# A change to a kernel

A Trainium2 kernel in raw Bass. Each change is traced through the code before it is run; then its result is given, and at the end why.

## The inputs

From the reference program:

~~~python
D_MODEL = 1024
BATCH = 1
SEQ = 256
DEPTH = 2
DEC_BATCH = 8
DEC_SEQ = 4
PAST_LEN = 256
PAGE_SIZE = 128
SSD_EXPAND = 2
D_INNER = SSD_EXPAND * D_MODEL
SSD_HEAD_DIM = 64
SSD_HEADS = D_INNER // SSD_HEAD_DIM
SSD_GROUPS = 8
SSD_HPG = SSD_HEADS // SSD_GROUPS
D_STATE = 128
CONV_WIDTH = 4
CONV_DIM = D_INNER + 2 * SSD_GROUPS * D_STATE
SSD_CHUNK = 128
ATTN_HEAD_DIM = 64
HEADS_PER_GROUP = 4
WINDOWS = (128, 512, 2048)
DILATIONS = (1, 4, 16)
N_DIL_GROUPS = 3
ATTN_HEADS = N_DIL_GROUPS * HEADS_PER_GROUP
ATTN_WIDTH = ATTN_HEADS * ATTN_HEAD_DIM
ATTN_OUT_WIDTH = HEADS_PER_GROUP * ATTN_HEAD_DIM
ATTN_BLOCK = 128
ATTN_SCALE = ATTN_HEAD_DIM ** -0.5
REL_BUCKETS = 32
REL_MAX_DIST = 2048
D_FF = 2816
FFN_RES = 0.5
NORM_EPS = 1e-6
IN_SIZES = (D_INNER, CONV_DIM, SSD_HEADS, ATTN_WIDTH, ATTN_WIDTH, ATTN_WIDTH, D_MODEL, D_MODEL)
IN_WIDTH = D_INNER + CONV_DIM + SSD_HEADS + 3 * ATTN_WIDTH + 2 * D_MODEL
kernel_name = 'hybrid_ssd_dilated_attn_decoder'
~~~

The reference program's inputs, by name, type and shape:

~~~text
x_prompt: float32 [1, 256, 1024]
x_sample: float32 [8, 4, 1024]
cache_kv_w128: float32 [2, 8, 128, 2, 4, 64]
cache_kv_w512: float32 [2, 8, 256, 2, 4, 64]
cache_kv_w2048: float32 [2, 8, 256, 2, 4, 64]
state_conv: float32 [2, 8, 3, 4096]
state_ssm: float32 [2, 8, 32, 64, 128]
rel_bias: float32 [32, 12]
ffn1_norm: float32 [2, 1024]
ffn1_w13: float32 [2, 1024, 5632]
ffn1_w2: float32 [2, 2816, 1024]
mix_norm: float32 [2, 1024]
w_in: float32 [2, 1024, 10528]
conv_w: float32 [2, 4, 4096]
conv_b: float32 [2, 4096]
dt_bias: float32 [2, 32]
a_log: float32 [2, 32]
d_skip: float32 [2, 32]
ssd_norm: float32 [2, 2048]
w_ssd_out: float32 [2, 2048, 1024]
w_attn_out: float32 [2, 256, 1024]
w_o: float32 [2, 1024, 1024]
ffn2_norm: float32 [2, 1024]
ffn2_w13: float32 [2, 1024, 5632]
ffn2_w2: float32 [2, 2816, 1024]
final_norm: float32 [1024]
~~~

## The kernel

This version passes the check below. Parts that the changes do not touch are left out, as marked.

~~~python
from contextlib import ExitStack
import numpy as np
import concourse.bass as bass
from concourse import mybir
F32 = mybir.dt.float32
F32R = mybir.dt.float32r
ALU = mybir.AluOpType
ACT = mybir.ActivationFunctionType
AX = mybir.AxisListType
P = 128
D = 1024
KD = D // P
TP = 256
NB, NT = 8, 4
TS = NB * NT
T = TP + TS
FF = 2816
KF = FF // P
DI = 2048
KI = DI // P
CONV = 4096
KC = CONV // P
CW = 4
HEADS = 32
HD = 64
NS = 128
G = 8
HPG = 4
AW = 768
NG = 3
# ... lines 31 to 34 left out
MASKED = -1e30
C_Z = 0
C_XBC = DI
C_DT = C_XBC + CONV
# ... lines 39 to 43 left out
CONVED = PADDED - (CW - 1)
PITCH = 320
KEYS = (128, 256, 64)
OLD = sum(KEYS)
NEW = NG * TS
KV_BUFS = 4
W_LINE = 384
CS_W = TP + TS + NB
E_W = P + TS + NB
UNIT = 2048
PAIRS_W13, PAIRS_W2, PAIRS_QKV, PAIRS_XBC, PAIRS_SIDE, PAIRS_G = 11, 6, 5, 8, 6, 2
PAIRS_SO, PAIRS_AO, PAIRS_WO = 4, 1, 2
OFF_W = RUN * NT
M_W13A = 0
M_W2A = M_W13A + PAIRS_W13
M_QKV = M_W2A + PAIRS_W2
# ... lines 60 to 64 left out
M_WO = M_SO + PAIRS_SO
M_W13B = M_WO + PAIRS_WO
M_W2B = M_W13B + PAIRS_W13
PAIRS = M_W2B + PAIRS_W2
# ... lines 69 to 71 left out
R_W2A, R_AO, R_SO, R_WO, R_W2B = 0, 4, 8, 12, 16
ROWS = 20
# ... lines 74 to 86 left out
def constants():
# ... lines 88 to 111 left out
    hot = np.zeros((P, OLD + NEW), f)
    mask = np.full((P, OLD + NEW), MASKED, f)
# ... lines 114 to 116 left out
    col = 0
# ... lines 118 to 138 left out
class Signal:
    def __init__(self, sem, per, credit=0):
        self.sem, self.per, self.credit = sem, per, credit
    def at(self, layer, n):
        return layer * self.per + (n + self.credit)
def trunk(nc, x_prompt, x_sample, cache_kv_w128, cache_kv_w512, cache_kv_w2048, state_conv, state_ssm,
          rel_bias, ffn1_norm, ffn1_w13, ffn1_w2, mix_norm, w_in, conv_w, conv_b, dt_bias, a_log,
          d_skip, ssd_norm, w_ssd_out, w_attn_out, w_o, ffn2_norm, ffn2_w13, ffn2_w2, final_norm,
          c_square, c_small, c_pick, c_line, c_line_mask, c_hot, c_mask, c_delta,
# ... lines 148 to 153 stand in the diff
    decay_dram = nc.dram_tensor("decay_sums", (HEADS, CS_W), F32, kind="Internal").ap()
    SKEWED = P * (W_LINE + 1)
    skewed = nc.dram_tensor("bias_skewed", (NG * HPG, SKEWED), F32, kind="Internal").ap()
# ... lines 157 to 165 left out
    raw = [place(f"w_raw{s}", [P, UNIT]) for s in range(2)]
    w_hi = [place(f"w_hi{s}", [P, UNIT], F32R) for s in range(2)]
# ... lines 168 to 181 left out
    bias_s = place("bias_sample", [P, OLD + NEW])
# ... lines 183 to 189 left out
    vec_a = place("vec_a", [P, P])
    vec_b = place("vec_b", [80, P])
    conv_wt = place("conv_wt", [P, CW * KC])
    vecs = place("vecs", [P, 80])
# ... lines 194 to 197 left out
    eps = place("eps", [P, 1])
    warm = place("warm", [P, 1])
# ... lines 200 to 239 left out
    hot = rf("hot", [P, OLD + NEW])
    mask = rf("mask", [P, OLD + NEW])
# ... lines 242 to 273 left out
    h0 = [r(f"h0_{n}", [P, NB, NS]) for n in range(3)]
    h0_t = r("h0_t", [P, NB, P])
    sums = r("sums", [P, HPG, 2, P])
    e_sums = [r(f"e_sums{n}", [P, 2, E_W]) for n in range(2)]
# ... lines 278 to 291 left out
    h_end = r("h_end", [P, 2, NS])
    xdt_s = r("xdt_s", [P, 256])
# ... lines 294 to 300 stand in the diff
    y_rms = place("y_rms", [P, G, T], at=R2 + 4 * 4 * T)
    merged = place("merged", [P, KD, T], at=R2)
    print_free = 229344 - cursor[0]
    assert print_free > 24000
    ps = nc.alloc_psum_tensor("ps", [P, 8, 512], F32)
    with ExitStack() as ctx:
        def sem(name, per, credit=0):
            return Signal(ctx.enter_context(nc.semaphore(name)), per, credit)
# ... lines 309 to 316 left out
        lines_ready = sem("lines_ready", 0)
# ... lines 318 to 321 left out
        raw_in = [sem(f"raw_in{s}", 16 * PAIRS) for s in range(2)]
        hi_ready = [sem(f"hi_ready{s}", PAIRS) for s in range(2)]
        lo_ready = [sem(f"lo_ready{s}", PAIRS, 1) for s in range(2)]
        unit_done = [sem(f"unit_done{s}", PAIRS, 1) for s in range(2)]
        evac = [sem(f"evac{s}", EVACS, 1) for s in range(2)]
# ... lines 327 to 334 stand in the diff
        squares_added = sem("squares_added", 2)
# ... lines 336 to 341 left out
        a_ready = sem("a_ready", 2 * PAIRS_W13)
        b_taken = sem("b_taken", 2 * PAIRS_W13)
        silu_ready = sem("silu_ready", 2 * PAIRS_W13)
        h_ready = sem("h_ready", 2 * PAIRS_W13)
# ... lines 346 to 358 left out
        kv_out = sem("kv_out", 16 * 6)
# ... lines 360 to 393 left out
        ssd_turned = sem("ssd_turned", G)
        b_ready = sem("b_ready", G)
        sums_in = sem("sums_in", 64 * G)
        seg_ready = sem("seg_ready", G)
        four_ready = sem("four_ready", G)
        b_turned = sem("b_turned", G)
        dec_ready = sem("dec_ready", G)
        e_ready = sem("e_ready", G)
        xdt_ready = sem("xdt_ready", G)
        m_ready = sem("m_ready", G)
        h_mid_product = sem("h_mid_product", G)
        h_mid_ready = sem("h_mid_ready", G)
        y_product = sem("y_product", G)
# ... lines 407 to 419 stand in the diff
        silu_z_ready = sem("silu_z_ready", G)
        z_used = sem("z_used", G)
# ... lines 422 to 436 left out
        KV_BANKS = (0, 1, 5, 6)
        XBC_BANK = 2
        SIDE_BANK = 2
        def wait(eng, signal, layer, n):
            eng.wait_ge(signal.sem, signal.at(layer, n))
        def settle(eng):
            eng.sem_inc(settled.sem, 1)
        @block.sync
        def _(sp):
            def unit(s, m, dst, src):
                sp.wait_ge(lo_ready[s].sem, m + 1)
                settle(sp)
                sp.dma_start(dst, src).then_inc(raw_in[s].sem, 16)
            def columns(w, l, first, n=256):
                return w[bass.ds(l, 1), :, bass.ds(first, n)].rearrange("a (k p) n -> p (a k) n", p=P)
            def panel(m, w, l, first0, first1):
                for s, first in enumerate((first0, first1)):
                    unit(s, m, raw[s][:].rearrange("p (k n) -> p k n", k=KD), columns(w, l, first))
            def rows(m, w, l, row0, kt=2):
                for s in range(2):
                    src = w[bass.ds(l, 1), bass.ds(row0 + s * kt * P, kt * P), :]
                    unit(s, m, raw[s][:, 0:kt * D].rearrange("p (k n) -> p k n", k=kt),
                         src.rearrange("a (k p) n -> p (a k) n", p=P))
            sp.dma_start(square[:], c_square).then_inc(const_in.sem, 16)
            sp.dma_start(x_in[:], x_prompt[0].rearrange("(c p) d -> p c d", p=P)).then_inc(x_in_ready.sem, 16)
# ... lines 462 to 470 stand in the diff
                               (V_SSD, ssd_norm)):
                    n = v.shape[1] // P
                    sp.dma_start(vec_b[row:row + n, :], v[bass.ds(l, 1)].rearrange("a (t c) -> (a t) c", c=P))\
# ... lines 474 to 491 stand in the diff
                wait(sp, row_evac, l, R_W2A + 4)
                settle(sp)
                sp.dma_start(conv_in[:], state_conv[bass.ds(l, 1)].rearrange("a b i c -> (a b i) c"))\
                    .then_inc(conv_state_in.sem, 16)
                panel(m + (M_QKV + 2), w_in, l, C_Q + 768, C_Q + 1024)
# ... lines 497 to 559 left out
                def side(n):
                    gate, j = side_unit(n)
# ... lines 562 to 569 stand in the diff
                decay_sums(0)
                for n in range(4):
# ... lines 572 to 574 left out
                for t in range(3):
                    states(t)
                decay_sums(1)
# ... lines 578 to 585 stand in the diff
                        else:
                            j = n - 2 * PAIRS_SIDE + G // 2
                            unit(n % 2, m + (M_SIDE + n // 2), raw[n % 2][:].rearrange("p (k n) -> p k n", k=KD),
                                 columns(w_in, l, C_G + 256 * j))
                rows(m + M_AO, w_attn_out, l, 0, 1)
                with sp.Fori(0, PAIRS_SO) as i:
# ... lines 592 to 607 stand in the diff
        def _(act):
            def high(m):
                for s in range(2):
                    high_unit(s, m)
            def high_unit(s, m):
                act.wait_ge(raw_in[s].sem, m * 16 + 16)
                act.wait_ge(unit_done[s].sem, m + 1)
                act.activation(w_hi[s][:], raw[s][:], ACT.Copy).then_inc(hi_ready[s].sem, 1)
            def norm(l, n, ready, m):
                for o in range(4):
                    wait(act, row_evac, l, ready + o + 1)
# ... lines 619 to 629 left out
            def high_half(s, m):
                act.wait_ge(raw_in[s].sem, m * 16 + 16)
                act.wait_ge(unit_done[s].sem, m + 1)
                act.activation(w_hi[s][:, 0:D], raw[s][:, 0:D], ACT.Copy).then_inc(hi_ready[s].sem, 1)
# ... lines 634 to 649 left out
            def swiglu(l, m0, n0):
                def silu(i):
                    act.wait_ge(a_ready.sem, l * a_ready.per + (n0 + 1 + i))
                    act.activation(silu_a[:], a_normed[:], ACT.Silu).then_inc(silu_ready.sem, 1)
                high_unit(1, l * PAIRS + (m0 + 1))
                silu(0)
                with act.Fori(1, PAIRS_W13) as i:
                    high_unit(0, l * PAIRS + (m0 + 1 + i))
                    silu(i)
# ... lines 659 to 669 stand in the diff
                             (line_hot[:], c_line), (line_mask[:], c_line_mask), (mask[:], c_mask)):
                act.dma_start(dst, src).then_inc(start_in.sem, 16)
            for q in range(NT):
# ... lines 673 to 681 stand in the diff
                swiglu(l, M_W13A, 0)
                norm(l, 2, R_W2A, m + M_QKV)
                high_unit(0, m + (M_QKV + 1))
                act.wait_ge(unit_done[0].sem, m + (M_QKV + 2))
# ... lines 686 to 690 left out
                act.wait_ge(unit_done[1].sem, m + (M_QKV + 2))
                act.activation(qkv[:, 0:2, :], ps[:, 2:4, 0:T], ACT.Copy).then_inc(evac[1].sem, 1)
                with act.Fori(1, PAIRS_QKV) as i:
                    for s in range(2):
                        high_unit(s, m + (M_QKV + 1 + i))
                        act.wait_ge(unit_done[s].sem, m + (M_QKV + 2 + i))
                        act.activation(qkv[:, bass.ds(i * 4 + (2 * s - 2), 2), :], ps[:, 2 * s:2 * s + 2, 0:T],
                                       ACT.Copy).then_inc(evac[s].sem, 1)
# ... lines 699 to 776 left out
                for n in range(2 * HPG):
                    k = n % 2 + 1
                    wait(act, pt_p_turned, l, n + 1)
                    src = ps[:, 4:6, 0:NG * P].rearrange("p k (g c) -> p k g c", g=NG)
# ... lines 781 to 787 left out
                act.drain()
# ... lines 789 to 792 left out
                def side(q):
# ... lines 794 to 802 left out
                    act.activation(dst, ps[:, SIDE_BANK, 0:T], ACT.Copy).then_inc(side_taken.sem, 1)
                    if half and not gate:
                        act.drain()
# ... lines 806 to 813 stand in the diff
                    last.then_inc(dec_ready.sem, 1)
# ... lines 815 to 823 stand in the diff
                    for n in range(2):
                        last = act.activation(b_diag[:, n, :], ps[:, 7, 256:384], ACT.Copy, scale=pick[:, n:n + 1])
# ... lines 826 to 830 left out
                    act.activation(h_mid[:], ps[:, 7, 0:256], ACT.Copy).then_inc(h_mid_ready.sem, 1)
# ... lines 832 to 836 left out
                    act.activation(h_end[:], ps[:, 7, 256:512].rearrange("p (t n) -> p t n", t=2), ACT.Copy)\
                        .then_inc(h_end_ready.sem, 1)
                    for t in range(2):
# ... lines 840 to 845 stand in the diff
                side_high(3 * G - 1)
                wait(act, z_used, l, G)
                for n in (3, 2, 1, 0):
                    if n == 1:
                        for j in range(3):
                            wait(act, h_new_out[j], l, h_new_out[j].per)
# ... lines 852 to 881 left out
        def _(dve):
# ... lines 883 to 918 left out
            def lead(l, n, gain, m):
# ... lines 920 to 930 left out
                dve.drain()
# ... lines 932 to 936 left out
                dve.drain()
            def low_half(s, m):
# ... lines 939 to 945 stand in the diff
                    dve.tensor_tensor(a_normed[:], ps[:, bank:bank + 2, 0:T], rinv_2, ALU.mult)\
                        .then_inc(a_ready.sem, 1)
                def value(i, bank):
                    dve.wait_ge(unit_done[1].sem, l * PAIRS + (m0 + 2 + i))
                    dve.tensor_tensor(b_normed[:], ps[:, bank:bank + 2, 0:T], rinv_2, ALU.mult)\
                        .then_inc(b_taken.sem, 1)
                    dve.drain()
                    dve.wait_ge(silu_ready.sem, l * silu_ready.per + (n0 + 1 + i))
                    dve.tensor_tensor(hidden[:], silu_a[:], b_normed[:], ALU.mult)
                    if isinstance(i, int):
                        hi, lo = h_hi[:, 2 * i:2 * i + 2, :], h_lo[:, 2 * i:2 * i + 2, :]
                    else:
                        hi, lo = h_hi[:, bass.ds(i * 2, 2), :], h_lo[:, bass.ds(i * 2, 2), :]
                    split(hi, lo, hidden[:]).then_inc(h_ready.sem, 1)
# ... lines 960 to 976 stand in the diff
                        dve.wait_ge(hi_ready[0].sem, following + 1)
                        dve.tensor_tensor(w_lo[0][:, 0:D], raw[0][:, 0:D], w_hi[0][:, 0:D].bitcast(F32),
                                          ALU.subtract).then_inc(lo_ready[0].sem, 1)
                    if o < 3:
                        wait(dve, banks_done, l, n0 + o + 1)
                    else:
                        wait(dve, unit_done[1], l, m_end)
                    dve.scalar_tensor_tensor(out=x[:, 2 * o:2 * o + 2, :], in0=ps[:, 2 * o:2 * o + 2, 0:T],
                                             scalar=factor, in1=x[:, 2 * o:2 * o + 2, :], op0=ALU.mult,
                                             op1=ALU.add).then_inc(row_evac.sem, 1)
            dve.memset(eps[:], EPS)
            dve.memset(q_diag[:], 0.0)
            dve.drain().then_inc(zeroed.sem, 1)
            for o in range(0, KD, 2):
                dve.wait_ge(x_turned.sem, o // 2 + 1)
                dve.tensor_copy(x[:, o:o + 2, :], ps[:, o:o + 2, 0:T]).then_inc(x_first.sem, 1)
            dve.wait_ge(bias_product.sem, 1)
            dve.tensor_tensor(bias_s[:, 0:OLD], ps[:, 4, 0:OLD], mask[:, 0:OLD], ALU.add)
            dve.tensor_tensor(bias_s[:, OLD:], ps[:, 1, 0:NEW], mask[:, OLD:], ALU.add)
# ... lines 996 to 1007 stand in the diff
                norm(l, 2, V_MIX)
# ... lines 1009 to 1015 stand in the diff
                for half in range(2):
                    h = slice(64 * half, 64 * half + 64)
                    dve.tensor_copy(skip[h, :], rows3[h, 2, half::2])
                dve.drain()
                dve.tensor_tensor(dt_w[2][:], dt_raw[:], bias3, ALU.add)
                dve.drain()
# ... lines 1022 to 1026 left out
                dve.drain()
                dve.reciprocal(z_[:], z_[:])
                dve.drain()
                dve.tensor_tensor(z_[:], z_[:], y_[:], ALU.mult)
                dve.drain()
                dve.tensor_tensor(z2[:], z_[:], z_[:], ALU.mult)
                dve.drain()
# ... lines 1034 to 1059 left out
                for n in range(9):
                    wait(dve, kv_turned, l, n + 1)
                    g, c = n // 3, n % 3
                    if c < 2:
                        dst, src = kv_p[:, c, g], ps[:, KV_BANKS[n % 4], :]
                    else:
                        dst, src = kv_s[:, g], ps[0:TS, KV_BANKS[n % 4], :]
                    dve.tensor_copy(dst, src.rearrange("p (k e) -> p k e", k=2)).then_inc(kv_copied.sem, 1)
                def xbc(n):
# ... lines 1069 to 1076 left out
                    for w in range(CW):
                        for t in range(2):
                            tile = 2 * n + t
                            src, dst = flat[:, tile, w:w + CONVED], acc[:, t, 0:CONVED]
# ... lines 1081 to 1143 left out
                for pair in range(2):
                    for half in range(2):
                        h = slice(64 * half, 64 * half + 64)
                        src = ps[h, 7, pair * P:(pair + 1) * P].rearrange("p (b n c) -> p n b c", b=4, n=2)
# ... lines 1148 to 1191 left out
                for g in range(G):
# ... lines 1193 to 1228 left out
                    dve.drain()
                    dve.tensor_tensor(off_t[:], off_t[:], ps[:, 0, 256:512].rearrange("p (t c) -> p t c", t=2), ALU.add)
                    dve.drain()
# ... lines 1232 to 1240 left out
                    if g + 1 < G:
                        decays(g + 1)
                    if g % 2 == 0:
# ... lines 1244 to 1250 stand in the diff
                    for t in range(2):
                        tile = 2 * g + t
                        last = dve.scalar_tensor_tensor(out=flat[:, tile, TP:T], in0=flat[:, tile, TP:T],
                                                        scalar=skip[:, tile:tile + 1], in1=off_s[:, t, :],
# ... lines 1255 to 1271 stand in the diff
                wait(dve, y_rms_ready, l, 1)
                wait(dve, conv_done_out, l, 32)
                wait(dve, h_end_out, l, 16 * G)
                for n in range(PAIRS_SO):
                    tiles = slice(4 * n, 4 * n + 4)
                    dve.reciprocal(y_rms[:, 2 * n:2 * n + 2], y_rms[:, 2 * n:2 * n + 2])
                    dve.drain()
# ... lines 1279 to 1283 left out
                    if n == 1:
                        wait(dve, unit_done[1], l, M_AO + 1)
                        for o in range(0, KD, 2):
                            dve.tensor_tensor(gates[:, KD + o:KD + o + 2, :], ps[:, o:o + 2, 0:T],
                                              gates[:, KD + o:KD + o + 2, :], ALU.mult).then_inc(row_evac.sem, 1)
                wait(dve, gates_ready, l, 1)
                wait(dve, unit_done[1], l, M_SO + PAIRS_SO)
                for o in range(0, KD, 2):
                    dve.tensor_tensor(merged[:, o:o + 2, :], ps[:, o:o + 2, 0:T], gates[:, o:o + 2, :], ALU.mult)\
                        .then_inc(row_evac.sem, 1)
                dve.drain()
                for n in range(2 * PAIRS_WO):
                    tiles = slice(2 * n, 2 * n + 2)
                    dve.tensor_tensor(merged[:, tiles], merged[:, tiles], gates[:, KD + 2 * n:KD + 2 * n + 2, :],
                                      ALU.add)
                    split(mg_hi[:, tiles], mg_lo[:, tiles], merged[:, tiles]).then_inc(merged_ready.sem, 1)
# ... lines 1300 to 1306 stand in the diff
            dve.drain().then_inc(end_normed.sem, 1)
# ... lines 1308 to 1311 left out
        def _(pool):
            def low_unit(s, m):
                pool.wait_ge(hi_ready[s].sem, m + 1)
                pool.tensor_tensor(w_lo[s][:], raw[s][:], w_hi[s][:].bitcast(F32), ALU.subtract)\
                    .then_inc(lo_ready[s].sem, 1)
            for s in range(2):
# ... lines 1318 to 1324 stand in the diff
            for g in range(NG):
                last = pool.tensor_tensor(rel_q[:, g], delta[:], rel4[:, 4 * g:4 * g + 4].unsqueeze(1).unsqueeze(3)
# ... lines 1327 to 1329 left out
            pool.wait_ge(lines_ready.sem, 1)
# ... lines 1331 to 1336 left out
            for h in range(NG * HPG):
                src = skewed[h, 0:P * W_LINE].rearrange("(p w) -> p w", p=P)[:, P - 1:P - 1 + 2 * P]
                pool.dma_start(bias_p[:, h, :], src).then_inc(bias_in.sem, 16)
            with pool.Fori(0, DEPTH) as l:
                m = l * PAIRS
                wait(pool, kv_copied, l, 9)
                for g in range(NG):
                    c0 = 1 if g == 0 else 0
                    dst = kv_prompt[g][bass.ds(l, 1), 0].rearrange("a (c p) k h e -> p (a c) (k h e)", p=P)
                    pool.dma_start(dst, kv_p[:, c0:, g].rearrange("p c k e -> p c (k e)"))\
                        .then_inc(kv_out.sem, 16)
                    dst = kv_sample[g][bass.ds(l, 1)].rearrange("a b t k h e -> (a b t) (k h e)")
                    pool.dma_start(dst, kv_s[:, g].rearrange("p k e -> p (k e)")).then_inc(kv_out.sem, 16)
# ... lines 1350 to 1356 left out
                for g in range(G):
                    wait(pool, h_end_ready, l, g + 1)
                    dst = ssm_prompt[bass.ds(l, 1), 0, HPG * g:HPG * g + HPG]\
# ... lines 1360 to 1369 stand in the diff
            for signal in (kv_out, conv_done_out, h_end_out, *h_new_out):
                pool.wait_ge(signal.sem, DEPTH * signal.per)
        @block.tensor
        def _(pe):
# ... lines 1374 to 1378 left out
            def u_part(l, n, part):
                pe.wait_ge(u_ready.sem, u_ready.at(l, 4 * n - 3 + part))
# ... lines 1381 to 1424 left out
            def rows(l, m0, n, hi, lo, ready, tail=0, low_banks=None):
                ready(0)
                if low_banks:
                    for part in range(2):
                        for s in range(2):
                            if part == 0:
                                pe.wait_ge(lo_ready[s].sem, l * PAIRS + (m0 + 2))
                            for k in range(2):
                                for o in range(4 - 4 * part, 8 - 4 * part):
                                    end = product(ps[:, o, 0:T], s, k * D + o * P, hi[:, 2 * s + k, :],
                                                  lo[:, 2 * s + k, :], s == 0 and k == 0, False)
                            if part:
                                end.then_inc(unit_done[s].sem, 1)
                        if part == 0:
                            low_banks()
                else:
                    row_unit(0, l * PAIRS + m0, 0, 2, hi, lo, True, False)
                    row_unit(1, l * PAIRS + m0, 2, 2, hi, lo, False, n == 1 and not tail)
                stop = n if tail else n - 1
                if stop > 1:
                    with pe.Fori(1, stop) as i:
                        ready(i)
                        for s in range(2):
                            row_unit(s, l * PAIRS + (m0 + i), 2 * s, 2, hi, lo, False, False, i * 4)
                if not tail and n > 1:
                    ready(n - 1)
                    row_unit(0, l * PAIRS + (m0 + n - 1), 4 * (n - 1), 2, hi, lo, False, False)
                    row_unit(1, l * PAIRS + (m0 + n - 1), 4 * (n - 1) + 2, 2, hi, lo, False, True)
                if tail:
                    tail_by_bank(l * PAIRS + (m0 + n), 4 * n, hi, lo)
# ... lines 1455 to 1458 left out
            def norm(l, n):
                for o in range(4):
                    wait(pe, squared, l, 4 * n - 3 + o)
# ... lines 1462 to 1468 stand in the diff
                wait(pe, squares_added, l, n // 2 + 1)
                for k in range(2):
                    last = pe.matmul(ps[:, SUM_BANK, 0:T], ones, full[:, k, :], start=(k == 0), stop=(k == 1))
                last.then_inc(sum_ready.sem, 1)
# ... lines 1473 to 1478 stand in the diff
                        pe.wait_ge(taken.sem, l * taken.per + (h - PAIRS_W13 + i))
                        panel_unit(s, l * PAIRS + (m0 + i))
                def low_banks():
                    wait(pe, h_ready, l, h)
                rows(l, m0 + PAIRS_W13, PAIRS_W2 - 1, h_hi, h_lo, tail=1, low_banks=low_banks,
                     ready=lambda i: pe.wait_ge(h_ready.sem, h_ready.at(l, h - PAIRS_W13 + 2) + 2 * i))
            def turn(out, src):
                p = src.shape[0]
                return pe.transpose(out, src, square[0:p, 0, 0:p])
# ... lines 1488 to 1496 left out
            pe.wait_ge(rel_q_ready.sem, 1)
            col = 0
            for g in range(NG):
                lhs = rel_q[:, g].rearrange("p b i q -> p (b i q)")
                pe.matmul(ps[:, 4, col:col + KEYS[g]], lhs, hot[:, col:col + KEYS[g]], start=True, stop=True)
                new = OLD + g * TS
                pe.matmul(ps[:, 1, g * TS:(g + 1) * TS], lhs, hot[:, new:new + TS], start=True, stop=True)
                last = pe.matmul(ps[0:HPG, (2, 3, 7)[g], 0:W_LINE], rel4[0:32, 4 * g:4 * g + 4], line_hot[:, g, :],
# ... lines 1505 to 1517 stand in the diff
                pe.wait_ge(lo_ready[0].sem, m + (M_QKV + 2))
# ... lines 1519 to 1533 left out
                turn(ps[:, 4, 2 * HEADS:3 * HEADS], dt_fm[:, TP:]).then_inc(dt_turned.sem, 1)
# ... lines 1535 to 1713 left out
                for g in range(G):
# ... lines 1715 to 1725 left out
                    for t in range(2):
# ... lines 1727 to 1733 stand in the diff
                    filled = fill(filled, 8)
# ... lines 1735 to 1754 left out
                    for t in range(2):
                        out = ps[:, 7, 256 + t * P:256 + (t + 1) * P]
# ... lines 1757 to 1765 stand in the diff
                        filled = fill(filled, 3 if t else 8)
# ... lines 1767 to 1780 left out
                wait(pe, y_read, l, G)
                wait(pe, state_read, l, 4 * G)
# ... lines 1783 to 1798 left out
                wait(pe, row_evac, l, R_AO + 4)
                rows(l, M_SO, PAIRS_SO, y_hi, y_lo, ready=lambda i: pe.wait_ge(y_ready.sem, y_ready.at(l, 1) + i))
                wait(pe, row_evac, l, R_SO + 4)
                for n in range(2 * PAIRS_WO):
                    wait(pe, merged_ready, l, n + 1)
                    if n < 2 * PAIRS_WO - 1:
                        row_unit(n % 2, m + (M_WO + n // 2), 2 * n, 2, mg_hi, mg_lo, n == 0, False)
# ... lines 1806 to 1812 stand in the diff
            pe.wait_ge(end_normed.sem, 1)
            for c in range(2):
                for k in range(KD):
                    last = turn(ps[:, 2 * c + k // 4, (k % 4) * P:(k % 4 + 1) * P], full[:, k, c * P:(c + 1) * P])
# ... lines 1817 to 1849 left out
~~~

## The check

Each version is built for the chip and then run in the instruction-level simulator with its race detector on. The run must end, and the outputs must be finite and agree with the reference within bounds. A version can fail by a data race, a semaphore race, a deadlock, NaN or inf, wrong values, a read of memory that it has not written, or a refusal by the build. The simulator fills memory that was never written with NaN and refuses most reads of bytes that still belong to an earlier tile.

## Change 1, to the kernel above

~~~diff
--- before.py
+++ after.py
@@ -148,6 +148,9 @@
           y_prompt, y_sample, kv0_prompt, kv1_prompt, kv2_prompt, conv_prompt, ssm_prompt,
           kv0_sample, kv1_sample, kv2_sample, conv_sample, ssm_sample):
     DEPTH = w_in.shape[0]
+    assert DEPTH == 2
+    def following_layer(l):
+        return 1 - l
     kv_prompt = (kv0_prompt, kv1_prompt, kv2_prompt)
     kv_sample = (kv0_sample, kv1_sample, kv2_sample)
     lines_dram = nc.dram_tensor("bias_lines", (NG * HPG, W_LINE), F32, kind="Internal").ap()
@@ -294,7 +297,7 @@
     xdte_s = r("xdte_s", [P, 256])
     b_diag = r("b_diag", [P, 2, NS])
     cbm_s = r("cbm_s", [TS, TS])
-    e_s = r("e_s", [P, 2, TS + NB])
+    e_s = [r(f"e_s{n}", [P, 2, TS + NB]) for n in range(2)]
     off_s = r("off_s", [P, 2, TS])
     assert r.now <= R1 + 33024, r.now - R1
     y_sq = place("y_sq", [P, KI, T], at=R2 + 4 * 1152)
@@ -327,8 +330,11 @@
         row_evac = sem("row_evac", ROWS, 4)
         banks_done = sem("banks_done", 9)
         early_hi = sem("early_hi", 2)
-        vec_in = sem("vec_in", 16 * 10)
-        vec_turned = sem("vec_turned", 1, 1)
+        early_in = sem("early_in", 32)
+        first_in = sem("first_in", 0)
+        vec_in = sem("vec_in", 16 * 7)
+        rows_in = sem("rows_in", 16 * 3)
+        vec_turned = sem("vec_turned", 1)
         vec_ready = sem("vec_ready", 1)
         rows_used = sem("rows_used", 1, 1)
         squared = sem("squared", 3 * 4)
@@ -407,13 +413,14 @@
         y_read = sem("y_read", G)
         h_end_ready = sem("h_end_ready", G)
         h_end_out = sem("h_end_out", 16 * G)
-        h0_in = [sem(f"h0_in{n}", 16 * len(range(n, KI, 3))) for n in range(3)]
+        h0_in = [sem(f"h0_in{n}", 16) for n in range(3)]
+        h0_later = [sem(f"h0_later{n}", 16 * (len(range(n, KI, 3)) - 1)) for n in range(3)]
         h0_turned = sem("h0_turned", KI)
         h0_t_ready = sem("h0_t_ready", KI)
         h0_product = sem("h0_product", KI)
         state_product = sem("state_product", G)
         state_read = sem("state_read", 4 * G)
-        h_new_ready = sem("h_new_ready", G)
+        h_new_ready = sem("h_new_ready", KI)
         h_new_out = [sem(f"h_new_out{n}", 16 * len(range(n, KI, 3))) for n in range(3)]
         side_first = sem("side_first", SIDE_TILES // 2)
         side_taken = sem("side_taken", SIDE_TILES)
@@ -462,9 +469,7 @@
             sp.dma_start(xs_in[:], x_sample.rearrange("b t d -> (b t) d")).then_inc(x_in_ready.sem, 16)
             sp.dma_start(small[:], c_small).then_inc(const_in.sem, 16)
             sp.dma_start(pick[:], c_pick).then_inc(const_in.sem, 16)
-            with sp.Fori(0, DEPTH) as l:
-                sp.wait_ge(vec_turned.sem, l + 1)
-                settle(sp)
+            def vectors(l):
                 sp.dma_start(vec_a[:], conv_w[bass.ds(l, 1)].rearrange("a i (t c) -> (a i t) c", c=P))\
                     .then_inc(vec_in.sem, 16)
                 for row, v in ((V_CONVB, conv_b), (V_F1, ffn1_norm), (V_MIX, mix_norm), (V_F2, ffn2_norm),
@@ -474,18 +479,33 @@
                         .then_inc(vec_in.sem, 16)
                 sp.dma_start(vec_b[V_FIN:V_FIN + KD, :], final_norm.rearrange("(t c) -> t c", c=P))\
                     .then_inc(vec_in.sem, 16)
+            def half_panel(part, w, l, first, n=256):
+                return (raw[0][:, part * D:(part + 1) * D].rearrange("p (k n) -> p k n", k=KD // 2)[:, :, 0:n],
+                        w[bass.ds(l, 1), part * 512:part * 512 + 512, bass.ds(first, n)]
+                        .rearrange("a (k p) n -> p (a k) n", p=P))
+            def tail(m, w, l, row0, following):
+                src = w[bass.ds(l, 1), bass.ds(row0, P), :]
+                unit(0, m, raw[0][:, 0:D].rearrange("p (k n) -> p k n", k=1), src.rearrange("a (k p) n -> p (a k) n", p=P))
+                sp.dma_start(*following).then_inc(early_in.sem, 16)
+                src = w[bass.ds(l, 1), bass.ds(row0 + P, P), :]
+                unit(1, m, raw[1][:, 0:D].rearrange("p (k n) -> p k n", k=1), src.rearrange("a (k p) n -> p (a k) n", p=P))
+            vectors(0)
+            sp.dma_start(*half_panel(1, ffn1_w13, 0, 0)).then_inc(first_in.sem, 16)
+            with sp.Fori(0, DEPTH) as l:
                 sp.wait_ge(rows_used.sem, l + 1)
                 settle(sp)
                 for n, v in enumerate((dt_bias, a_log, d_skip)):
                     sp.dma_start(rows3[:, n, :], v[bass.ds(l, 1)].broadcast_to((P, HEADS)))\
-                        .then_inc(vec_in.sem, 16)
+                        .then_inc(rows_in.sem, 16)
                 m = l * PAIRS
-                with sp.Fori(0, PAIRS_W13) as i:
+                unit(0, m, *half_panel(0, ffn1_w13, l, 0))
+                unit(1, m, raw[1][:].rearrange("p (k n) -> p k n", k=KD), columns(ffn1_w13, l, FF))
+                with sp.Fori(1, PAIRS_W13) as i:
                     panel(m + (M_W13A + i), ffn1_w13, l, i * 256, FF + i * 256)
                 with sp.Fori(0, PAIRS_W2 - 1) as i:
                     rows(m + (M_W2A + i), ffn1_w2, l, i * 512)
-                rows(m + (M_W2A + PAIRS_W2 - 1), ffn1_w2, l, (PAIRS_W2 - 1) * 512, 1)
-                unit(0, m + M_QKV, raw[0][:].rearrange("p (k n) -> p k n", k=KD)[:, :, 0:P], columns(w_in, l, C_DT, P))
+                tail(m + (M_W2A + PAIRS_W2 - 1), ffn1_w2, l, (PAIRS_W2 - 1) * 512, half_panel(1, w_in, l, C_DT, P))
+                unit(0, m + M_QKV, *half_panel(0, w_in, l, C_DT, P))
                 unit(1, m + M_QKV, raw[1][:].rearrange("p (k n) -> p k n", k=KD), columns(w_in, l, C_Q))
                 panel(m + (M_QKV + 1), w_in, l, C_Q + 256, C_Q + 512)
                 sp.wait_ge(lines_out.sem, 16)
@@ -562,8 +582,6 @@
                     unit(n % 2, m + (M_SIDE + n // 2), raw[n % 2][:].rearrange("p (k n) -> p k n", k=KD),
                          columns(w_in, l, (C_G if gate else C_Z) + 256 * j))
                 def states(t):
-                    if t >= 3:
-                        wait(sp, h_new_out[t % 3], l, 16 * (t // 3))
                     settle(sp)
                     src = state_ssm[bass.ds(l, 1), :, 2 * t:2 * t + 2].rearrange("a b h p n -> (a h p) b n")
                     sp.dma_start(h0[t % 3][:], src).then_inc(h0_in[t % 3].sem, 16)
@@ -578,8 +596,6 @@
                 for g in range(G):
                     if g + 2 < G:
                         decay_sums(g + 2)
-                    for t in range(2 * g + 3, min(2 * g + 5, KI)):
-                        states(t)
                     for n in range(3 * g // 2 + 4, (3 * g + 3) // 2 + 4):
                         if n < 2 * PAIRS_SIDE:
                             side(n)
@@ -592,16 +608,23 @@
                     rows(m + (M_SO + i), w_ssd_out, l, i * 512)
                 with sp.Fori(0, PAIRS_WO) as i:
                     rows(m + (M_WO + i), w_o, l, i * 512)
-                with sp.Fori(0, PAIRS_W13) as i:
+                panel(m + M_W13B, ffn2_w13, l, 0, FF)
+                sp.wait_ge(vec_turned.sem, l + 1)
+                settle(sp)
+                vectors(following_layer(l))
+                with sp.Fori(1, PAIRS_W13) as i:
                     panel(m + (M_W13B + i), ffn2_w13, l, i * 256, FF + i * 256)
                 with sp.Fori(0, PAIRS_W2 - 1) as i:
                     rows(m + (M_W2B + i), ffn2_w2, l, i * 512)
-                rows(m + (M_W2B + PAIRS_W2 - 1), ffn2_w2, l, (PAIRS_W2 - 1) * 512, 1)
+                tail(m + (M_W2B + PAIRS_W2 - 1), ffn2_w2, l, (PAIRS_W2 - 1) * 512,
+                     half_panel(1, ffn1_w13, following_layer(l), 0))
             unit(0, DEPTH * PAIRS, raw[0][:, 0:8], w_o[0, 0:P, 0:8])
             sp.wait_ge(end_copied.sem, 2)
             sp.dma_start(y_prompt[0].rearrange("(c p) d -> p c d", p=P), y_out[:]).then_inc(end_out.sem, 16)
             sp.dma_start(y_sample.rearrange("b t d -> (b t) d"), y_out_s[:]).then_inc(end_out.sem, 16)
             sp.wait_ge(end_out.sem, 32)
+            sp.wait_ge(vec_in.sem, (DEPTH + 1) * 112)
+            sp.wait_ge(early_in.sem, DEPTH * 32)
             for s in range(2):
                 sp.wait_ge(raw_in[s].sem, 16 * (DEPTH * PAIRS + 1 - s))
         @block.scalar
@@ -659,11 +682,12 @@
                     high_unit(1, l * PAIRS + (m0 + 1 + i))
                 with act.Fori(0, PAIRS_W2 - 2) as i:
                     high(l * PAIRS + (PAIRS_W13 + m0 + 1 + i))
-                for s in range(2):
-                    high_half(s, l * PAIRS + (m0 + PAIRS_W13 + PAIRS_W2 - 1))
+                high_half(0, l * PAIRS + (m0 + PAIRS_W13 + PAIRS_W2 - 1))
+                wait(act, early_in, l, 16 * (n0 // PAIRS_W13 + 1))
+                act.activation(w_hi[0][:, D:], raw[0][:, D:], ACT.Copy).then_inc(early_hi.sem, 1)
+                high_half(1, l * PAIRS + (m0 + PAIRS_W13 + PAIRS_W2 - 1))
                 following = l * PAIRS + (m0 + PAIRS_W13 + PAIRS_W2)
                 act.wait_ge(raw_in[0].sem, following * 16 + 16)
-                act.activation(w_hi[0][:, D:], raw[0][:, D:], ACT.Copy).then_inc(early_hi.sem, 1)
                 act.wait_ge(unit_done[0].sem, following + 1)
                 act.activation(w_hi[0][:, 0:D], raw[0][:, 0:D], ACT.Copy).then_inc(hi_ready[0].sem, 1)
             for dst, src in ((delta[:], c_delta.rearrange("p (b i q) -> p b i q", b=NB, i=HPG)), (hot[:], c_hot),
@@ -673,9 +697,11 @@
                 act.dma_start(rel4[32 * q:32 * q + 32, :], rel_bias).then_inc(start_in.sem, 16)
             act.wait_ge(zeroed.sem, 1)
             act.wait_ge(const_in.sem, 48)
+            act.wait_ge(first_in.sem, 16)
             high_unit(0, 0)
             with act.Fori(0, DEPTH) as l:
                 m = l * PAIRS
+                act.activation(warm[:], eps[:], ACT.Copy)
                 act.wait_ge(x_first.sem, 4)
                 wait(act, vec_ready, l, 1)
                 lead(l, 1, R_W2B - ROWS, V_F1, m)
@@ -806,8 +832,7 @@
                         act.activation(silu_z[:], silu_z[:], ACT.Silu).then_inc(silu_z_ready.sem, 1)
                 def side_high(q):
                     high_unit(q // 2 % 2, m + (M_SIDE + q // 4 + 1))
-                wait(act, kv_out, l, 16 * 6)
-                for g in range(G):
+                def decay_exps(g):
                     wait(act, seg_ready, l, g + 1)
                     for c in range(2):
                         last = act.activation(dec[c][:], dec[c][:], ACT.Exp)
@@ -815,9 +840,12 @@
                     act.activation(dec_s[:], dec_s[:], ACT.Exp)
                     wait(act, sums_in, l, 64 * (g + 1))
                     act.activation(e_off[:], e_sums[g % 2][:, :, 0:P], ACT.Exp)
-                    if g:
-                        wait(act, state_read, l, 4 * g)
-                    act.activation(e_s[:], e_sums[g % 2][:, :, P:], ACT.Exp).then_inc(e_ready.sem, 1)
+                    if g >= 2:
+                        wait(act, state_read, l, 4 * (g - 1))
+                    act.activation(e_s[g % 2][:], e_sums[g % 2][:, :, P:], ACT.Exp).then_inc(e_ready.sem, 1)
+                wait(act, kv_out, l, 16 * 6)
+                decay_exps(0)
+                for g in range(G):
                     wait(act, b_turned, l, g + 1)
                     for c in range(2):
                         act.activation(b_tm[:, c, :], ps[:, 7, c * P:(c + 1) * P], ACT.Copy)
@@ -840,6 +868,8 @@
                         wait(act, h0_turned, l, 2 * g + t + 1)
                         act.activation(h0_t[:], ps[:, 4:6, :].rearrange("p k (b c) -> p (k b) c", c=P), ACT.Copy)\
                             .then_inc(h0_t_ready.sem, 1)
+                        if t and g + 1 < G:
+                            decay_exps(g + 1)
                         side(3 * g + 1 + t)
                         if t == 0 and g % 2 == 0:
                             side_high(3 * g + 1)
@@ -939,7 +969,10 @@
                 dve.wait_ge(hi_ready[s].sem, m + 1)
                 dve.tensor_tensor(w_lo[s][:, 0:D], raw[s][:, 0:D], w_hi[s][:, 0:D].bitcast(F32), ALU.subtract)\
                     .then_inc(lo_ready[s].sem, 1)
-            def swiglu(l, m0, n0):
+            def take_vectors():
+                dve.tensor_copy(conv_wt[:], ps[:, 5, T:T + P])
+                dve.tensor_copy(vecs[:], ps[:, 6, T:T + 80]).then_inc(vec_ready.sem, 1)
+            def swiglu(l, m0, n0, vectors=False):
                 rinv_2 = rinv[:].unsqueeze(1).broadcast_to((P, 2, T))
                 def gate(i, bank):
                     dve.wait_ge(unit_done[0].sem, l * PAIRS + (m0 + 2 + i))
@@ -960,17 +993,23 @@
                 gate(0, 4)
                 low_unit(1, l * PAIRS + (m0 + 1))
                 value(0, 6)
-                with dve.Fori(1, PAIRS_W13) as i:
+                def pair(i):
                     gate(i, 0)
                     low_unit(0, l * PAIRS + (m0 + 1 + i))
                     value(i, 2)
                     low_unit(1, l * PAIRS + (m0 + 1 + i))
+                if vectors:
+                    pair(1)
+                    dve.wait_ge(vec_turned.sem, l + 2)
+                    take_vectors()
+                with dve.Fori(2 if vectors else 1, PAIRS_W13) as i:
+                    pair(i)
                 with dve.Fori(0, PAIRS_W2 - 2) as i:
                     low(l * PAIRS + (m0 + PAIRS_W13 + 1 + i))
-                for s in range(2):
-                    low_half(s, l * PAIRS + (m0 + PAIRS_W13 + PAIRS_W2 - 1))
+                low_half(0, l * PAIRS + (m0 + PAIRS_W13 + PAIRS_W2 - 1))
                 wait(dve, early_hi, l, n0 // PAIRS_W13 + 1)
                 dve.tensor_tensor(w_lo[0][:, D:], raw[0][:, D:], w_hi[0][:, D:].bitcast(F32), ALU.subtract)
+                low_half(1, l * PAIRS + (m0 + PAIRS_W13 + PAIRS_W2 - 1))
             def add_to_x(l, m_end, n0, factor, following=None):
                 for o in range(4):
                     if following is not None and o == 2:
@@ -996,12 +1035,11 @@
             dve.tensor_tensor(lines[:, 0:2], ps[0:HPG, 2:4, 0:W_LINE], line_mask[:, 0:2], ALU.add)
             dve.tensor_tensor(lines[:, 2], ps[0:HPG, 7, 0:W_LINE], line_mask[:, 2], ALU.add)\
                 .then_inc(lines_ready.sem, 1)
+            dve.wait_ge(vec_turned.sem, 1)
+            take_vectors()
+            dve.drain()
             with dve.Fori(0, DEPTH) as l:
                 m = l * PAIRS
-                wait(dve, vec_turned, l, 1)
-                dve.tensor_copy(conv_wt[:], ps[:, 0, 0:P])
-                dve.tensor_copy(vecs[:], ps[:, 0, P:P + 80]).then_inc(vec_ready.sem, 1)
-                dve.drain()
                 lead(l, 1, V_F1, m)
                 swiglu(l, M_W13A, 0)
                 add_to_x(l, M_W2A + PAIRS_W2, B_W2A, 0.5, m + M_QKV)
@@ -1009,7 +1047,7 @@
                 low_unit(1, m + M_QKV)
                 with dve.Fori(0, PAIRS_QKV) as i:
                     low(m + (M_QKV + 1 + i))
-                wait(dve, vec_in, l, 160)
+                wait(dve, rows_in, l, 48)
                 wait(dve, dt_turned, l, 1)
                 bias3 = rows3[:, 0, :].unsqueeze(1).broadcast_to((P, 3, HEADS))
                 dve.tensor_copy(dt_raw[:], ps[:, 4, 0:3 * HEADS].rearrange("p (c h) -> p c h", c=3))
@@ -1244,7 +1282,7 @@
                         side_low(3 * g + 1)
                     wait(dve, h0_product, l, 2 * g + 2)
                     y_s, old = (ps[:, 3, at:at + 2 * TS].rearrange("p (t c) -> p t c", t=2) for at in (320, 384))
-                    dve.tensor_tensor(off_s[:], old, e_s[:, :, 0:TS], ALU.mult)
+                    dve.tensor_tensor(off_s[:], old, e_s[g % 2][:, :, 0:TS], ALU.mult)
                     dve.drain()
                     dve.tensor_tensor(off_s[:], off_s[:], y_s, ALU.add)
                     dve.drain()
@@ -1255,17 +1293,22 @@
                                                         op0=ALU.mult, op1=ALU.add)
                     last.then_inc(y_read.sem, 1)
                     wait(dve, state_product, l, g + 1)
-                    for j in range(4):
-                        for t in range(2):
-                            tile = 2 * g + t
-                            for b in (2 * j, 2 * j + 1):
-                                at = t * 256 + b % 2 * NS
-                                last = dve.scalar_tensor_tensor(out=h0[tile % 3][:, b, :], in0=h0[tile % 3][:, b, :],
-                                                                scalar=e_s[:, t, TS + b:TS + b + 1],
-                                                                in1=ps[:, 4 + j, at:at + NS], op0=ALU.mult,
-                                                                op1=ALU.add)
-                        last.then_inc(state_read.sem, 1)
-                    dve.drain().then_inc(h_new_ready.sem, 1)
+                    def new_state(t, j):
+                        tile = 2 * g + t
+                        for b in (2 * j, 2 * j + 1):
+                            at = t * 256 + b % 2 * NS
+                            last = dve.scalar_tensor_tensor(out=h0[tile % 3][:, b, :], in0=h0[tile % 3][:, b, :],
+                                                            scalar=e_s[g % 2][:, t, TS + b:TS + b + 1],
+                                                            in1=ps[:, 4 + j, at:at + NS], op0=ALU.mult, op1=ALU.add)
+                        return last
+                    new_state(0, 3)
+                    new_state(1, 3).then_inc(state_read.sem, 1)
+                    for t in range(2):
+                        for j in range(3):
+                            last = new_state(t, j)
+                            if t:
+                                last.then_inc(state_read.sem, 1)
+                        dve.drain().then_inc(h_new_ready.sem, 1)
                 side_low(3 * G - 1)
                 dve.drain().then_inc(rows_used.sem, 1)
                 times_z(G - 1)
@@ -1300,7 +1343,7 @@
                 low_unit(0, m + M_W13B)
                 add_to_x(l, M_WO + PAIRS_WO, B_WO, 1.0)
                 lead(l, 3, V_F2, m + M_W13B)
-                swiglu(l, M_W13B, PAIRS_W13)
+                swiglu(l, M_W13B, PAIRS_W13, True)
                 add_to_x(l, M_W2B + PAIRS_W2, B_W2B, 0.5, m + PAIRS)
             dve.wait_ge(end_rms.sem, 1)
             normed(V_FIN)
@@ -1318,7 +1361,6 @@
                 pool.sem_inc(lo_ready[s].sem, 1)
                 pool.sem_inc(unit_done[s].sem, 1)
                 pool.sem_inc(evac[s].sem, 1)
-            pool.sem_inc(vec_turned.sem, 1)
             pool.sem_inc(rows_used.sem, 1)
             pool.sem_inc(row_evac.sem, 4)
             pool.wait_ge(start_in.sem, 16 * 9)
@@ -1360,10 +1402,16 @@
                         .rearrange("a h p n -> (a h p) n")\
                         .rearrange("(t q) n -> q t n", t=2)
                     pool.dma_start(dst, h_end[:]).then_inc(h_end_out.sem, 16)
-                    wait(pool, h_new_ready, l, g + 1)
                     for t in (2 * g, 2 * g + 1):
+                        wait(pool, h_new_ready, l, t + 1)
+                        settle(pool)
                         dst = ssm_sample[bass.ds(l, 1), :, 2 * t:2 * t + 2].rearrange("a b h p n -> (a h p) b n")
                         pool.dma_start(dst, h0[t % 3][:]).then_inc(h_new_out[t % 3].sem, 16)
+                    for t in range(2 * g + 3, min(2 * g + 5, KI)):
+                        wait(pool, h_new_out[t % 3], l, 16 * (t // 3))
+                        settle(pool)
+                        src = state_ssm[bass.ds(l, 1), :, 2 * t:2 * t + 2].rearrange("a b h p n -> (a h p) b n")
+                        pool.dma_start(h0[t % 3][:], src).then_inc(h0_later[t % 3].sem, 16)
                 with pool.Fori(PAIRS_SIDE, PAIRS_SIDE + PAIRS_G + PAIRS_SO + PAIRS_AO + PAIRS_WO - 1) as i:
                     for s in range(2):
                         low_unit(s, m + (M_SIDE + 1 + i))
@@ -1462,7 +1510,7 @@
                     for k in (2 * o, 2 * o + 1):
                         last = pe.matmul(ps[:, 0, 0:T], ones, full[:, k, :], start=(k == 0), stop=(k == KD - 1))
                 last.then_inc(sum_ready.sem, 1)
-            def swiglu(l, m0, n, ready, h):
+            def swiglu(l, m0, n, ready, h, vectors=False):
                 wait(pe, row_evac, l, ready + 3)
                 panel_unit(0, l * PAIRS + m0, (l, n), 4)
                 panel_unit(1, l * PAIRS + m0, None, 4)
@@ -1473,6 +1521,9 @@
                 panel_unit(0, l * PAIRS + (m0 + 1))
                 wait(pe, rms_ready, l, n)
                 panel_unit(1, l * PAIRS + (m0 + 1))
+                if vectors:
+                    wait(pe, vec_in, l, 2 * vec_in.per)
+                    turn_vectors()
                 with pe.Fori(2, PAIRS_W13) as i:
                     for s in range(2):
                         taken = b_taken if s else a_ready
@@ -1505,13 +1556,14 @@
                                  start=True, stop=True)
                 col += KEYS[g]
             last.then_inc(bias_product.sem, 1)
+            def turn_vectors():
+                turn(ps[:, 5, T:T + P], vec_a[:])
+                turn(ps[:, 6, T:T + 80], vec_b[:]).then_inc(vec_turned.sem, 1)
+            pe.wait_ge(vec_in.sem, vec_in.per)
+            turn_vectors()
+            pe.wait_ge(lines_ready.sem, 1)
             with pe.Fori(0, DEPTH) as l:
                 m = l * PAIRS
-                wait(pe, vec_in, l, 160)
-                wait(pe, row_evac, l, R_W2B - ROWS + 1)
-                turn(ps[:, 0, 0:P], vec_a[:])
-                turn(ps[:, 0, P:P + 80], vec_b[:]).then_inc(vec_turned.sem, 1)
-                pe.wait_ge(lines_ready.sem, 1)
                 swiglu(l, M_W13A, 1, R_W2B - ROWS, PAIRS_W13)
                 norm(l, 2)
                 wait(pe, row_evac, l, R_W2A + 4)
@@ -1727,7 +1779,7 @@
                         last = turn(ps[:, 1, 256 + t * P:256 + (t + 1) * P], four[:, t].rearrange("p j c -> p (j c)"))
                     last.then_inc(ssd_turned.sem, 1)
                     if g:
-                        wait(pe, state_read, l, 4 * g)
+                        wait(pe, state_read, l, 4 * g - 3)
                     for c in range(2):
                         turn(ps[:, 7, c * P:(c + 1) * P], fb[:, c * P:(c + 1) * P])
                     turn(ps[:, 7, 256:384], four[:, 2].rearrange("p j c -> p (j c)")).then_inc(b_turned.sem, 1)
@@ -1757,9 +1809,14 @@
                         pe.matmul(out, xdte[:, 2, t * P:(t + 1) * P], b_tm[:, 0, :], start=True, stop=False)
                         last = pe.matmul(out, xdte[:, 1, t * P:(t + 1) * P], b_tm[:, 1, :], start=False, stop=True)
                     last.then_inc(y_product.sem, 1)
+                    if g:
+                        wait(pe, state_read, l, 4 * g)
                     for t in range(2):
                         tile = 2 * g + t
-                        wait(pe, h0_in[tile % 3], l, 16 * (tile // 3 + 1))
+                        if tile < 3:
+                            wait(pe, h0_in[tile], l, 16)
+                        else:
+                            wait(pe, h0_later[tile % 3], l, 16 * (tile // 3))
                         for b in range(NB):
                             last = turn(ps[:, 4 + b // 4, (b % 4) * P:(b % 4 + 1) * P], h0[tile % 3][:, b, :])
                         last.then_inc(h0_turned.sem, 1)
@@ -1806,7 +1863,7 @@
                     else:
                         pe.wait_ge(lo_ready[1].sem, m + (M_WO + n // 2 + 2))
                         end_by_bank(1, 2 * n, mg_hi, mg_lo)
-                swiglu(l, M_W13B, 3, R_WO, 2 * PAIRS_W13)
+                swiglu(l, M_W13B, 3, R_WO, 2 * PAIRS_W13, True)
             wait(pe, row_evac, DEPTH, 0)
             pe.wait_ge(end_squared.sem, 1)
             column_sums(4, full, range(KD)).then_inc(end_sum.sem, 1)
~~~

### Trace

1. The hunks, in order.
- Header: `following_layer(l)` returns `1 - l`; DEPTH is asserted to be 2.
- `e_s` becomes two [P,2,40] tiles.
- Semaphores: `early_in` 32, `first_in`, `vec_in` 112, `rows_in` 48, `vec_turned` without credit, `h0_in` 16, `h0_later`, `h_new_ready` 16.
- SP: `vectors` is hoisted and prefetches the next layer; `half_panel` and `tail` load the upper half of `raw[0]` early; later `h0` loads leave SP.
- ACT: early upper half; `decay_exps(g+1)` moves into group g; a `warm` Copy.
- DVE: `take_vectors` reads PSUM banks 5 and 6 from column T; `new_state` takes j=3 first.
- Pool: `h0` reloads, waits per tile.
- PE: `turn_vectors`, `state_read` waits split into 4g-3 and 4g, `h0_later` waits.

2. `vec_in` count. `vectors` issues vec_a (1), five of `vec_b`, and the final norm: 7 DMAs, 112. Calls: `vectors(0)`, then one per layer, so 336 in all. PE waits 112 first, then `l*112+224`: 224 and 336. SP waits `vec_turned >= l+1` before rewriting vec_a and vec_b: 1, then 2. The turns raise it to 1, 2, 3, and DVE waits 1, 2, 3 in the same order. No count misses, and a later batch cannot fill an earlier wait.

3. `rows_in`: three DMAs, 48; DVE waits `l*48+48`. The rewrite follows `rows_used >= l+1`. That closes.

4. Can the vector exchange deadlock? In layer l, PE turns after `panel_unit(1, m0+1)`. SP has issued `vectors` before the i=1 panel, and its wait is already met by the preceding turn. DVE waits `vec_turned >= l+2` only after `pair(1)`, whose products PE made before the turn. The next PE trip, i=2, wants `a_ready` at 13, which is gate(1), already done. There is no cycle.

5. Old readers of `vecs`. `take_vectors` runs on DVE after `pair(1)` of the second FFN. The gain V_F2 is consumed by the lead, and DVE's gate waits `unit_done` of products made from it. ACT waits `vec_ready` at l+1: 1, 2. The next layer's data is there before its lead.

6. PSUM columns. T is 288; 288+128=416 and 288+80=368, both under 512. Bank 5 columns 0:T were read by `gate(0, 4)`, bank 6 by `value(0, 6)`. Is PE's turn ordered after both? `panel_unit(1, m0+1)` needs the low half made by `low_unit(1, m0+1)`, which DVE issues after `gate(0, 4)`; bank 5 is ordered. `value(0, 6)` comes after that low unit, and PE's first wait on `b_taken` is in the Fori from 2, later than the turn. So bank 6 has a TensorE write at 288:368 and a VectorE read at 0:288 with no printed edge. The bytes are disjoint. The Trainium skill, in its PSUM page, says the collision is per bank and quadrant when both access at once, not per address. In time, the read follows the low unit at once, while PE must first run a whole panel unit of many matmuls with N=288, then a DMA wait. Simultaneous access does not occur on the expected schedule. This remains the weak place.

7. Next writers of banks 5 and 6 after the turn: `rows` in `low_banks`, banks 4 to 7. PE has by then passed i=10, with `a_ready` covering gate(9), issued on DVE after `take_vectors`. Before the loop, the first layer's panel into banks 4 and 5 uses u parts that DVE's lead makes after `take_vectors`. Closed. The wait between the x copies and the first turns is in left-out lines; bank 7 is written by the bias products before the turns.

8. `tail`. Unit 0 waits `lo_ready[0] >= m+1`, so both halves of `raw[0]` are free; the early DMA writes D: only, the tail 0:D only. ACT's `high_half(0, ...)` waits `unit_done[0]`, so w_hi D: is free of the preceding unit's reads. `early_in`: ACT waits `l*32+16` for n0=0 and `l*32+32` for n0=11, matching two DMAs per layer. DVE takes the low D: after `early_hi`, then `low_half(1, ...)`. The following unit's 0:D waits for `low_half(0, ...)`. SP unit 1 needs no later event. Closed.

9. First and last trips. For l=0 the upper half arrives under `first_in`, and ACT waits 16 before `high_unit(0, 0)`. For l=1 it arrives by `tail` with `following_layer(0)=1`. The final tail reads layer 0 and is followed by the eight-column dummy; the data goes unused, and SP waits `early_in` 64. `half_panel(1)` is rows 512:1024 into k 4..7, as `columns` lays them. For dt only 128 of each 256 columns are fresh; the others hold earlier weights, not unwritten bytes.

10. `1 - l` needs a reversed subtraction on a loop value. Printed code uses `FF + i * 256` and `i * 4 + (...)`, not that form. Nothing printed refuses it.

11. `e_s`. ACT for g>=2 waits `state_read >= 4(g-1)`: g=2 waits 4, all of group 0; g=7 waits 24, group 5. DVE raises it once after `new_state(1, 3)` and three times in t=1: four per group. Reads of `e_s[g % 2]` end at the fourth. The growth is 320 bytes; the region's total cannot be formed.

12. `decay_exps(g+1)` within t=1 of group g. `seg_ready` comes from DVE's `decays(g + 1)`, placed before its wait on `h0_product` 2g+2, so ACT's stop there depends on nothing ACT still owes. `e_off` of group g appears consumed by the off_t work ahead of `decays`; that exact line is left out. `sums_in` for g+1 needs SP units at most (3g-3)//2+3 (3 for g=0), which wait for lows of highs ACT made in earlier groups or before the first. No cycle.

13. Bank 7 and banks 4 to 6. PE's bank 7 turns wait 4g-3, the first increment of group g-1, after both j=3 reads. The `h0` turns into banks 4 and 5 wait 4g. b_diag's rewrite follows `b_turned`, which PE issues after the preceding state products. Middle products between these waits are partly left out.

14. `h0` reloads. g=0: Pool stores tiles 0 and 1 after `h_new_ready` 1, 2, then loads 3 (slot 0, after 16) and 4 (slot 1, after 16). g=6 loads only 15 after `h_new_out[0]` 80; g=7 none. PE waits `h0_later`: tile 15 wants 80 of per 80, tile 14 wants 64 of per 64. DVE's `drain` for t=0 covers j=3 and j 0..2. The Trainium skill's DMA page requires the full completion count before dependent work, and these waits ask for it.

15. Weighing. Counts, slots and waits agree. The riskiest access is the turn into bank 6 beside `value(0, 6)`: no edge orders them, yet bytes are disjoint and PE's intervening `panel_unit(1, l * PAIRS + (m0 + 1))` keeps them apart in time. If the detector orders whole banks, the failure would be a bank conflict. The expected result is a pass.

Verdict before the run: it passes the check (chance of passing: 66 in 100).

### Result

The version failed with a data race.

~~~text
PsumBankConflict: PSUM bank conflict (core 0): PE WRITE(ps) and the earlier DVE READ(ps) both use PSUM bank 6, partitions 0-31, and nothing orders them: the earlier instruction is DVE instruction #911 and engine PE is only synchronized with DVE instructions through #910.
Prior Instruction I-3991 : DVE TensorTensor wait:S[unit_done1]>=R[DVE_tmp_3977] out=[dt.float32@b_normed_115_set:[[576, 128], [1, 576]]] in=[dt.float32@ps_set+3072:[[4096, 128], [512, 2], [1, 288]], dt.float32@rinv_111_set:[[288, 128], [0, 2], [1, 288]]] op=AluOpType.mult  update:S[b_taken]++1
Current Instruction I-9371 :  PE Matmult out=[dt.float32@ps_set+3360:[[4096, 128], [1, 80]]] in=[dt.float32@square_66_set:[[512, 80], [1, 80]], dt.float32@vec_b_70_set:[[128, 80], [1, 128]]] start_tensor_calc=True stop_tensor_calc=True is_transpose=True tile_size=(128, 128) tile_position=(0, 0)  update:S[vec_turned]++1
~~~

## Trying a fix

Step 6 found this: PE I-9371 is `turn(ps[:, 6, T:T + 80], vec_b[:])` (3360 = 6*512 + 288), and DVE I-3991, #911, is `value(0, 6)`. `b_taken` must cover that read: count l*22 + 12, which `h - PAIRS_W13 + 1` gives.

~~~diff
--- before.py
+++ after.py
@@ -1524,4 +1524,5 @@
                 if vectors:
                     wait(pe, vec_in, l, 2 * vec_in.per)
+                    wait(pe, b_taken, l, h - PAIRS_W13 + 1)
                     turn_vectors()
                 with pe.Fori(2, PAIRS_W13) as i:
~~~

`b_taken` reaches l*22 + 12 when the bank 6 read ends, so both turns follow it. `value(0, 6)` needs only products PE issued earlier, so no cycle arises, and all increments come from DVE in order. The turns before the layer loop likely follow the x copies, since the bias products reuse banks 4 and 7. The remaining risk is a fault in later code of the large change, such as the `h0` reloads, which the first stop hid. Chance of passing: 77 in 100.

The patched version passed the check.

The run confirms that this one missing order stopped the version; the patched version was not run on a chip. The patch cures it: the turn follows the read of its bank. PE gives up running the turns beside `value(0, 6)`, but its next trip waits for `gate(1, 0)`, which is later on DVE anyway. The wait would also serve before `panel_unit(1, l * PAIRS + (m0 + 1))`, holding that panel too. The forecast's start-up order rests on left-out lines.

## Why change 1 failed

The check counts a PSUM conflict per bank and partition quadrant, as "PSUM bank 6, partitions 0-31" in the message shows: two engines there need an order even on disjoint columns. The Trainium skill's PSUM page agrees for accesses at the same time. Before the change, the turns went to bank 0 behind a `row_evac` wait. A real overlap on a chip would raise `PSUM_COLLISION`; whether the intervening panel always outlasts the read was not run.

The trace in hindsight. Step 6 reached the exact pair and stated "no printed edge", then set it aside, while still calling it the weak place, with "Simultaneous access does not occur on the expected schedule." Step 15 repeated this: the panel unit "keeps them apart in time". A likely duration cannot stand in for a semaphore, and the page quoted in step 6 says to guard by bank and quadrant, not by address, so the disjoint bytes were no defence.

The printed lines pointed to the fault: PE's first printed `b_taken` wait in `swiglu` sits inside `pe.Fori(2, PAIRS_W13)`, after the turns. The body of `panel_unit` is left out; the message, which has PE synchronized only through #910, settles that it adds no such order. Steps 2 and 4, on the counts and the missing cycle in the vector exchange, hold.

To carry over. When a change puts a new TensorE write into spare columns of a PSUM bank, find, for every other engine's access to that bank in a 32-partition quadrant that the write touches, the semaphore that orders it before or after the write. Disjoint columns, or many matmuls in between, do not replace that edge.
